# A change to a kernel

A Trainium2 kernel in raw Bass. Each change is traced through the code before it is run; then its result is given, and at the end why.

## The inputs

From the reference program:

~~~python
D_MODEL = 1024
BATCH = 1
SEQ = 128
DEPTH = 2
DEC_BATCH = 1
DEC_SEQ = 256
PAST_LEN = 128
GRID_W = 64
N_MIXERS = 2
N_HYENA_LAYERS = (DEPTH + 1) // 2
N_ATTN_LAYERS = DEPTH // 2
SHORT_CONV = 3
FILTER_HIDDEN = 64
N_BANDS = 16
POS_EMB_DIM = 1 + 2 * N_BANDS
DECAY_TARGET = 1e-2
FAST_DECAY_PCT = 0.3
SLOW_DECAY_PCT = 1.5
N_HEADS = 16
HEAD_DIM = D_MODEL // N_HEADS
WIN_ROWS = 8
WIN_COLS = 16
Q_BLOCK = 128
N_GROUPS = 4
EXPERTS_PER_GROUP = 4
N_EXPERTS = N_GROUPS * EXPERTS_PER_GROUP
TOP_K = 2
D_EXPERT = 512
DEEPNORM_ALPHA = (2 * DEPTH) ** 0.25
DEEPNORM_BETA = (8 * DEPTH) ** -0.25
LN_EPS = 1e-5
kernel_name = 'hybrid_hyena_natten_hmoe_diffusion_step'
~~~

The reference program's inputs, by name, type and shape:

~~~text
x_prompt: float32 [1, 128, 1024]
x_sample: float32 [1, 256, 1024]
cache_k: float32 [1, 1, 16, 128, 64]
cache_v: float32 [1, 1, 16, 128, 64]
c: float32 [1, 1024]
c_ctx: float32 [1024]
w_ada: float32 [2, 1024, 6144]
b_ada: float32 [2, 6144]
ln_g: float32 [2, 2, 1024]
ln_b: float32 [2, 2, 1024]
hy_w_in: float32 [1, 1024, 3072]
hy_b_in: float32 [1, 3072]
hy_conv_w: float32 [1, 3, 3072]
hy_conv_b: float32 [1, 3072]
hy_f_w1: float32 [1, 33, 64]
hy_f_b1: float32 [1, 64]
hy_f_w2: float32 [1, 64, 64]
hy_f_b2: float32 [1, 64]
hy_f_w3: float32 [1, 64, 2048]
hy_f_freq: float32 [1, 64]
hy_decay: float32 [1, 2048]
hy_d: float32 [1, 1024]
hy_w_out: float32 [1, 1024, 1024]
hy_b_out: float32 [1, 1024]
na_w_qkv: float32 [1, 1024, 3072]
na_b_qkv: float32 [1, 3072]
na_rpb: float32 [1, 16, 15, 31]
na_w_out: float32 [1, 1024, 1024]
na_b_out: float32 [1, 1024]
moe_w_group: float32 [2, 1024, 4]
moe_b_group: float32 [2, 4]
moe_w_expert: float32 [2, 1024, 16]
moe_b_expert: float32 [2, 16]
moe_w_up: float32 [2, 16, 1024, 1024]
moe_w_down: float32 [2, 16, 512, 1024]
~~~

## The kernel

This version passes the check below. Parts that the changes do not touch are left out, as marked.

~~~python
import itertools
import math
from contextlib import ExitStack
import numpy as np
import concourse.bass as bass
from concourse import mybir
D = 1024
KT = D // 128
PROMPT, SAMPLE = 128, 256
TOK = PROMPT + SAMPLE
TT = TOK // 128
COND = [0, 1, 1]
DEPTH = 2
HEADS, DH = 16, 64
PAST = 128
GRID_W, ROWS, WIN_ROWS, WIN_COLS = 64, SAMPLE // 64, 8, 16
PAIRS = HEADS // 2
# ... lines 18 to 43 left out
W_AT, W_SLOT, W_COUNT, W_PREV = {}, [], [], []
def place_weights():
    free, held, last, loads = list(range(RING)), [], {}, {}
    for name in LOAD_ORDER:
        n = PIECES.get(name, 1)
        W_AT[name] = len(W_SLOT)
# ... lines 50 to 67 left out
def ending(l):
    return [(f"out{l}_00", 1), (f"out{l}_01", 1), (f"out{l}_10", 1), (f"xf{l}_0", 2), (f"out{l}_11", 1), (f"logit{l}_0", 1), (f"tok{l}_0", 2),
            (f"out{l}_20", 1), (f"xf{l}_1", 2), (f"out{l}_21", 1), (f"logit{l}_1", 1), (f"tok{l}_1", 2),
            (f"gf{l}", 1), (f"xf{l}_2", 2), (f"logit{l}_2", 1), (f"tok{l}_2", 2), (f"rank{l}", 1)]
G_AT = {}
_at = 0
for _name, _n in [("mlp0", 1), ("decay0", 1), ("decay1", 1), ("mlp1", 1), ("decay2", 1), ("decay3", 1),
                  ("cond0", 1), ("filt0", 4), ("cond0_sum", 1), ("cond1", 1), ("filt1", 4), ("cond1_sum", 1),
                  ("cond2", 1), ("filt2", 4), ("cond2_sum", 1), ("cond3", 1), ("cond3_sum", 1), ("xm0", 8),
                  *[p for s in range(IN_W) for p in ((f"in_{s}", 4), *([(f"filtK{q}", 4) for q in range(3)] if s == 0 else []))
                    if s < 5],
# ... lines 79 to 91 stand in the diff
            shift = bank - G_AT[fixed] % 8
    return (g + shift) % 8
V_ADA, V_CC, V_CS, V_BQK = 0, 96, 104, 112
V_BIN, V_CW, V_CB = 128, 152, 224
V_LNG, V_LNB = 248, 280
V_COLS = 312
# ... lines 98 to 174 left out
def build(nc, A, y_prompt, y_sample, new_k, new_v):
# ... lines 176 to 180 left out
    with ctx:
        origin = (nc.sbuf_base + 31) // 32 * 32
        def at(name, shape, offset, dt=f32):
            return nc.alloc_sbuf_tensor_at(name, shape, dt, offset=origin + offset)
        RA = RING * 16384
        RX0 = RA + 12288 + 12384
        RTOK = RX0 + 12384
        RK = RTOK + 12288
        RM = RK + 24576
# ... lines 190 to 193 left out
        hT = at("hT", [128, KT, TOK], RA)
# ... lines 195 to 204 left out
        Y = at("Y", [128, 3, 2, D], RA)
        kT = at("kT", [128, KT, TOK], RA + 12288)
# ... lines 207 to 209 left out
        dabs = at("dabs", [128, 2 * D], RX0)
# ... lines 211 to 213 left out
        tok = at("tok", [128, TT, D], RTOK)
        fw3 = at("fw3", [128, D], RTOK)
# ... lines 216 to 228 left out
        decay = at("decay", [128, 3, 2 * D], RK)
        K = at("K", [128, 3, 2, D], RK)
        rows = at("rows", [128, 2, D], RK)
        row_beta = at("row_beta", [128, D], RA + 12288)
        rows_moe = at("rows_moe", [128, 3, D], RK + 8192)
        PT = at("PT", [128, 2, 2, 384], RK)
        bm = at("bm", [128, 3, 2, 384], RK + 6144)
        vctx = at("vctx", [128, D], RK + 15360)
# ... lines 237 to 244 stand in the diff
        Lg = at("Lg", [128, TT, 20], RM + 768)
        ohg = at("ohg", [128, TT, 4], RM + 1024)
        o1 = at("o1", [128, TT, 4], RM + 1088)
        o2 = at("o2", [128, TT, 4], RM + 1152)
# ... lines 249 to 259 left out
        order_key, order_rank, order_at, base_new = (at(n, [128, EXPERTS], RM + 3520 + 64 * i)
                                                     for i, n in enumerate(("order_key", "order_rank", "order_at", "base_new")))
# ... lines 262 to 285 left out
        ohk = at("ohk", [128, TOK], RM + 13312)
        arow_at = [at("arow0", [128, 2, 512], RS + 12288 + 4096), at("arow1", [128, 2, 512], RS + 12288)]
        ytmp = [at("tmp", [128, 2, 512], RM + 10240), at("ytmp1", [128, 2, 512], RS + 12288 + 4096)]
        tmp = ytmp[0]
# ... lines 290 to 295 stand in the diff
        first = at("first", [128, V_COLS + 136], o); o += 4 * V_COLS + 544
        VT, ident, cols = first[:, 0:V_COLS], first[:, V_COLS:V_COLS + 128], first[:, V_COLS + 128:V_COLS + 136]
        mod = [at(f"mod{l}", [128, 48, 2], o + 384 * l) for l in range(2)]; o += 768
        scond = at("scond", [128, KT, 32], o); o += 1024
# ... lines 300 to 307 left out
        ps = [ctx.enter_context(nc.psum_tensor(f"bank{i}", [128, 512], f32)) for i in range(8)]
# ... lines 309 to 312 left out
        group_ready = sem("group_ready")
        evacuated = [sem(f"evacuated{b}") for b in range(8)]
        first_in, x_in, filt_in, rows_in, rows_moe_in, moe_in, att_in, dft_in, skip_in, skip_ready = (
            sem(n) for n in ("first_in", "x_in", "filt_in", "rows_in", "rows_moe_in", "moe_in", "att_in", "dft_in", "skip_in", "skip_ready"))
        scond_ready, mod_ready, scond_zero = sem("scond_ready"), sem("mod_ready"), sem("scond_zero")
# ... lines 318 to 335 left out
        s_ready, max_ready, p_ready, rden_ready, t_ready, pv_done, o_evac, bias_in, pad_ready = (
            sem(n) for n in ("s_ready", "max_ready", "p_ready", "rden_ready", "t_ready", "pv_done", "o_evac",
                             "bias_in", "pad_ready"))
        pt_ready = [sem(f"pt_ready{i}") for i in range(2)]
        scaled = [sem(f"scaled{i}") for i in range(2)]
        bias_in = [sem(f"bias_in{i}") for i in range(3)]
        kv_out = sem("kv_out")
# ... lines 343 to 361 left out
        def w_view(i, k, n):
            return ring[W_SLOT[i]][:, :].rearrange("p (k n) -> p k n", k=k)
        def cond_rows(l):
            return ring[W_SLOT[W_AT[f"sb{l}"]]]
        def summand(q, c):
            return cond_rows(0)[:, 3 * D:4 * D] if c == 0 else w_view(W_AT["dot0_9"], 4, D)[:, q, :]
# ... lines 368 to 371 left out
        def wait_weights(eng, i):
            eng.wait_ge(w_loaded[W_SLOT[i]], 16 * W_COUNT[i])
        def wait_group(eng, g):
            eng.wait_ge(group_ready, g + 1)
        def wait_evacuated(eng, g):
            eng.wait_ge(evacuated[g % 8], g // 8 + 1)
        def wait_all_evacuated(eng, end):
            for g in range(end - 8, end):
                wait_evacuated(eng, g)
        @block.sync
        def _(sp):
            def last_group(j):
                for seg, _, _ in COND_SEG:
                    if j == W_AT[seg]:
                        return G_AT[seg]
                for l in range(DEPTH):
                    if 0 <= j - W_AT[f"out{l}"] < OUT_W:
                        return G_AT[f"out{l}_2{j - W_AT[f'out{l}']}"]
                for s in range(IN_W):
                    if j == W_AT[f"in_{s}"]:
# ... lines 392 to 398 stand in the diff
                    return
                for l in range(DEPTH):
                    m = W_AT[f"moe{l}"]
                    if m <= j < m + MOE_W:
                        sp.wait_ge(expert_done[l], (j - m) // 3 + 1)
                        return
                    if j == W_AT[f"sb{l}"]:
# ... lines 406 to 408 left out
                    for r, n in enumerate(DOTS[l]):
                        if j == W_AT[f"dot{l}_{n}"]:
# ... lines 411 to 415 left out
                sp.wait_ge(group_ready, last_group(j) + 1)
            def load(i, src, k):
                wait_slot_free(i)
                sp.dma_start(w_view(i, k, 4096 // k), src.rearrange("(k p) n -> p k n", p=128)
                             ).then_inc(w_loaded[W_SLOT[i]], 16)
            def load_biases():
                sp.wait_ge(ln_done, TT * 2)
                sp.wait_ge(rows_landed, 1)
                for m in range(2 * PAIRS):
                    if m >= 3:
                        sp.wait_ge(max_ready, 2 * (PAIRS + m - 2))
                    sp.dma_start(bm[:, m % 3, :, 0:SAMPLE], A["na_bias"][m]).then_inc(bias_in[m % 3], 16)
            def experts(l):
                up, down = A["moe_w_up"][l], A["moe_w_down"][l]
                first = W_AT[f"moe{l}"]
                def piece(i, src):
                    sp.dma_start(w_view(i, 4, 1024), src.rearrange("o (k p) n -> p (o k) n", p=128)
# ... lines 433 to 441 left out
                for i in range(MOE_W):
# ... lines 443 to 456 left out
                    elif i == RING or i == RING + 1:
                        sp.wait_ge(group_ready, G_AT[f"out{l}_21"] + 1)
                        if l == 1:
                            sp.wait_ge(kv_out, 32)
                    elif i == RING + 2:
                        sp.wait_ge(group_ready, G_AT[f"tok{l}_2"] + 2)
# ... lines 463 to 471 left out
            def rows_after_experts(l):
                sp.wait_ge(expert_done[l], EXPERTS - 1)
                for src, r in ((A["ln_g"][l, 1], 1), (A["ln_b"][l, 1], 2)):
                    sp.dma_start(rows_moe[:, r, :], bass.AP(src.tensor, src.offset, [[0, 128], [1, D]])).then_inc(rows_moe_in, 16)
# ... lines 476 to 503 left out
            sp.dma_start(dabs[0:1, :], bass.AP(A["hy_decay"].tensor, A["hy_decay"].offset, [[0, 1], [1, 2 * D]])).then_inc(dabs_in, 16)
            for d in range(2):
                sp.dma_start(fw3[d * FH:(d + 1) * FH, :], A["hy_f_w3"][0][:, d * D:(d + 1) * D]).then_inc(filt_in, 16)
# ... lines 507 to 512 left out
            for name in LOAD_ORDER[LOAD_ORDER.index("in_0"):LOAD_ORDER.index("out0")]:
                load_named(name)
                if name == "in_0":
                    sp.dma_start(dft[:], A["k_dft"]).then_inc(dft_in, 16)
                    sp.wait_ge(group_ready, G_AT["decay3"] + 1)
                    sp.dma_start(skip[0:1, :], bass.AP(A["hy_d"].tensor, A["hy_d"].offset, [[D, 1], [1, D]])).then_inc(skip_in, 16)
# ... lines 519 to 543 left out
        def _(pool):
# ... lines 545 to 584 left out
            def load_rows(l, bias):
                row_to_all(rows[:, 0, :], bias, D).then_inc(rows_in, 16)
                row_to_all(rows[:, 1, :], A["ln_g"][l, 0], D).then_inc(rows_in, 16)
            def load_beta(l):
                row_to_all(row_beta[:], A["ln_b"][l, 0], D).then_inc(rows_in, 16)
            def moe_side(l):
# ... lines 591 to 601 left out
                for t in range(TT):
                    for h in range(2):
                        wait_evacuated(pool, G_AT[f"tok{l}_{t}"] + h)
# ... lines 605 to 609 left out
                def picks_link(ins):
                    ins.then_inc(S["picks_step"], 1)
# ... lines 612 to 636 left out
                pool.wait_ge(evacuated[G_AT[f"gf{l}"] % 8], G_AT[f"gf{l}"] // 8 + 1)
# ... lines 638 to 645 left out
            pool.wait_ge(group_ready, G_AT["inv"] + KT)
# ... lines 647 to 650 left out
            pool.dma_start(kctxT[:], A["cache_kT"].rearrange("(k p) t -> p k t", p=128)).then_inc(att_in, 16)
            pool.dma_start(vctx[:].rearrange("t (h d) -> t h d", d=DH),
                           A["cache_v"][0, 0].rearrange("h t d -> t h d")).then_inc(att_in, 16)
            row_to_all(bv[:], A["na_b_qkv"][:, 2 * D:3 * D], D).then_inc(att_in, 16)
            pool.wait_ge(rows_landed, 1)
            nc.gpsimd.memset(bm[:, :, :, SAMPLE:], 0.0).then_inc(pad_ready, 1)
# ... lines 657 to 663 stand in the diff
            load_rows(1, A["na_b_out"])
            load_beta(1)
            moe_side(1)
            pool.wait_ge(rows_moe_in, 64)
# ... lines 668 to 671 left out
                pool.wait_ge(prompt_scaled, h + 1)
                nc.gpsimd.tensor_tensor(x[:, 0, hs], x[:, 0, hs], rows_moe[:, 2, hs], ALU.add).then_inc(prompt_done, 1)
        @block.tensor
        def _(pe):
# ... lines 676 to 681 stand in the diff
            def cond_rows_of(k):
                name, l, n0 = COND_SEG[k]
                i = W_AT[name]
                out = bank(G_AT[name])
                wait_weights(pe, i)
                w = w_view(i, 8, 512)
                for j in range(KT):
                    q = slice(32 * (j % 4), 32 * (j % 4) + 32)
                    last = mm(out[q, :], scond[:, j, :], w[:, j, :], j < 4, j >= 4)
                last.then_inc(group_ready, 1)
            def cond_sum_of(k):
                name, l, n0 = COND_SEG[k]
                out = bank(G_AT[f"{name}_sum"])
                wait_evacuated(pe, G_AT[name])
                for f in range(4):
                    last = mm(out[:, 2 * f:2 * f + 2], arow_at[l][:, n0 % 2, f * 128:(f + 1) * 128], cond_sum[:])
                last.then_inc(group_ready, 1)
            def gates(name, l, first_col, conds=(0, 1)):
                for c in conds:
                    for h in range(2):
                        g = G_AT[name] + 2 * (c - conds[0]) + h
                        out = bank(g)
                        for j in range(4):
                            col = mod[l][:, first_col + 4 * h + j, c:c + 1]
                            last = mm(out[:, j * 128:(j + 1) * 128], col.to_broadcast([128, 128]), ident[:])
                        last.then_inc(group_ready, 1)
            def transpose_tiles(name, src, count):
                for j in range(count):
                    out = bank(G_AT[name] + j)
                    for t in range(TT):
                        last = nc.tensor.transpose(out[:, t * 128:(t + 1) * 128], src[:, t, j * 128:(j + 1) * 128], ident[:])
                    last.then_inc(group_ready, 1)
            def turn_tile(name, src, t):
                for h in range(2):
                    out = bank(G_AT[name] + h)
                    for j in range(4):
                        last = nc.tensor.transpose(out[:, j * 128:(j + 1) * 128], src(4 * h + j, t), ident[:])
                    last.then_inc(group_ready, 1)
            def x_block(j, t):
                return x[:, t, j * 128:(j + 1) * 128]
            def to_tokens(name, src):
                for t in range(TT):
                    for h in range(2):
# ... lines 725 to 727 left out
                        last.then_inc(group_ready, 1)
            pe.wait_ge(mlp_in, 16)
            mm(bank(G_AT["mlp0"])[0:FH, 0:TOK], fw1, feat).then_inc(group_ready, 1)
            pe.wait_ge(row_ready, 1)
            pe.wait_ge(ones_ready, 1)
            def spread_decay(c):
                mm(bank(G_AT[f"decay{c}"])[:, :], ones[:], dabs[0:1, 512 * c:512 * c + 512]).then_inc(group_ready, 1)
            def filter_taps(t):
                for h in range(2):
                    for d in range(2):
                        f = slice(d * FH, (d + 1) * FH)
                        mm(bank(G_AT[f"filt{t}"] + 2 * h + d)[:, :], mh2[f, t * 128:(t + 1) * 128],
                           fw3[f, h * 512:(h + 1) * 512]).then_inc(group_ready, 1)
# ... lines 741 to 743 left out
            mm(bank(G_AT["mlp1"])[:, 0:TOK], fw2, mh1[:]).then_inc(group_ready, 1)
# ... lines 745 to 761 left out
            def spectrum_into(out, q, h, cos_src, sin_src):
                cs = slice(h * 512, (h + 1) * 512)
                for r, src in enumerate((cos_src, sin_src)):
# ... lines 765 to 770 left out
                    last.then_inc(group_ready, 1)
            pe.wait_ge(x_in, 32)
            transpose_tiles("xm0", x, KT)
            for s in range(IN_W):
                i = W_AT[f"in_{s}"]
                w = w_view(i, 8, 512)
                if s == 0:
                    pe.wait_ge(in0_half, 16)
                    for k in range(KT):
# ... lines 780 to 782 left out
                        for f in range(4):
                            last = mm(bank(G_AT["in_0"] + f)[:, 0:TOK], w[:, k, f * 128:(f + 1) * 128], hT0[:, k, :], k == 0, k == KT - 1)
                            if k == KT - 1:
                                last.then_inc(group_ready, 1)
                else:
                    wait_weights(pe, i)
                for f in range(4 if s > 0 else 0):
# ... lines 790 to 792 left out
                    last.then_inc(group_ready, 1)
                if s == 0:
# ... lines 795 to 799 left out
                    for h in range(2):
                        cs = slice(h * 512, (h + 1) * 512)
                        for r, src in enumerate((hsum, hdif)):
                            for k in range(2):
                                mm(bank(G_AT[f"filtK{1 + h}"] + 2 * r + k)[:, :], (Cs, Ss)[r][:, k, 0:128], src[:, 1 + k, cs]
                                   ).then_inc(group_ready, 1)
# ... lines 806 to 824 left out
            def sample_back(j):
# ... lines 826 to 831 left out
                last.then_inc(group_ready, 1)
# ... lines 833 to 843 left out
            pe.wait_ge(mod_ready, 2)
            gates("gm0", 0, 16)
            wait_all_evacuated(pe, G_AT["out0_00"])
            def project_out(l, src):
                def half(t, h):
# ... lines 849 to 854 left out
                    last.then_inc(group_ready, 1)
                def turn(t):
                    for h in range(2):
# ... lines 858 to 861 left out
                        last.then_inc(group_ready, 1)
                def logits(t):
# ... lines 864 to 868 left out
                    last.then_inc(group_ready, 1)
# ... lines 870 to 885 left out
                pe.wait_ge(mod_ready, (3, 5)[l])
# ... lines 887 to 892 left out
                last.then_inc(group_ready, 1)
# ... lines 894 to 896 left out
            def moe(l):
# ... lines 898 to 901 left out
                wait_evacuated(pe, G_AT[f"tok{l}_1"] + 1)
# ... lines 903 to 915 left out
                last.then_inc(group_ready, 1)
                wait_evacuated(pe, G_AT[f"logit{l}_2"])
                for h in range(2):
                    wait_evacuated(pe, G_AT[f"tok{l}_2"] + h)
# ... lines 920 to 939 left out
                def expert(e, nb, base):
# ... lines 941 to 969 left out
                    mm(ps[0][0:2, 0:2], ident[:, 0:2], ident[:, 0:2]).then_inc(expert_done[l], 1)
# ... lines 971 to 994 left out
                for h in range(2):
                    last = mm(ps[6 + h][:, :], eye_alpha[:], x[:, 2, 512 * h:512 * h + 512], True, False)
# ... lines 997 to 1017 left out
            turn_tile("xm1_0", x_block, 0)
            pe.wait_ge(norm_done, 2 * TT + 4)
            turn_tile("xm1_1", x_block, 1)
            pe.wait_ge(norm_done, 2 * TT + 6)
            turn_tile("xm1_2", x_block, 2)
# ... lines 1023 to 1025 left out
            for s in range(4):
                i = W_AT[f"qkv_{s}"]
                wait_weights(pe, i)
                w = w_view(i, 8, 512)
                for f in range(4):
                    out = bank(G_AT["qk"] + 4 * s + f)
# ... lines 1032 to 1062 stand in the diff
                    for i in range(2):
                        last = mm(S[i][:, 0:PROMPT], q[i], kT[d[i], j, 0:PROMPT])
                else:
                    for i in range(2):
                        mm(S[i][:, 0:SAMPLE], q[i], kT[d[i], j, PROMPT:TOK])
                    for i in range(2):
                        last = mm(S[i][:, SAMPLE:SAMPLE + PAST], q[i], kctxT[d[i], j, :])
                last.then_inc(s_ready, 1)
            def flip(u):
                pe.wait_ge(scaled[0], u + 1)
# ... lines 1073 to 1081 stand in the diff
            def weigh(u):
                t, j = divmod(u, PAIRS)
                quad = u // 4
# ... lines 1085 to 1091 stand in the diff
                        hs = slice((2 * j + i) * DH, (2 * j + i + 1) * DH)
# ... lines 1093 to 1104 stand in the diff
            moe(1)
        @block.scalar
        def _(act):
            act.wait_ge(first_in, 16)
# ... lines 1109 to 1111 left out
            def cond_rows_copied(k):
# ... lines 1113 to 1115 left out
                nc.scalar.activation(arow_at[l][:, n0 % 2, :], ps[bank_of(g)][:, :], ACT.Copy).then_inc(evacuated[g % 8], 1)
            def cond_sum_copied(k):
# ... lines 1118 to 1120 left out
                nc.scalar.activation(mod[l][:, 4 * n0:4 * n0 + 4, :].rearrange("p f c -> p (f c)"), ps[bank_of(g)][:, 0:8],
                                     ACT.Copy).then_inc(evacuated[g % 8], 1)
            def decays(t):
                nc.scalar.activation(decay[:, t, :], dabs[:], ACT.Exp, scale=cols[:, t:t + 1]).then_inc(decay_ready, 1)
# ... lines 1125 to 1141 left out
            def condition_rows(l):
                wait_weights(act, W_AT[f"sb{l}"])
                both = cond_rows(l)[:, 0:2 * D]
                nc.scalar.activation(both, both, ACT.Silu).then_inc(sb_ready, 1)
            def spectrum_copied(q, r, h, g):
                wait_group(act, g)
                nc.scalar.activation(K[:, q, r, h * 512:(h + 1) * 512], ps[bank_of(g)][:, :], ACT.Copy).then_inc(evacuated[g % 8], 1)
            def modulate_odd(name, l, shift, scale, dst=hT):
                for j in range(1, KT, 2):
# ... lines 1151 to 1155 left out
                    last.then_inc(evacuated[g % 8], 1)
            act.wait_ge(mod_ready, 1)
# ... lines 1158 to 1161 left out
            def middle_tap(n):
                wait_evacuated(act, G_AT[f"in_{n // 4}"] + n % 4)
                before = acc_before(n)
                if before is not None and before < 2 * KT:
                    act.wait_ge(z_used, before + 1)
                elif before is not None:
                    act.wait_ge(u_ready, before - 2 * KT + 1)
# ... lines 1169 to 1176 left out
            for n in range(24):
# ... lines 1178 to 1184 left out
                last.then_inc(evacuated[g % 8], 1)
# ... lines 1186 to 1201 left out
            for n in range(6):
                g = G_AT["ut"] + n
                wait_group(act, g)
                nc.scalar.activation(tok[:, n // 2, (n % 2) * 512:(n % 2 + 1) * 512], ps[bank_of(g)][:, :], ACT.Copy
                                     ).then_inc(evacuated[g % 8], 1)
# ... lines 1207 to 1215 left out
            def center_tile(n, t):
                act.wait_ge(mean_ready, TT * n + t + 1)
                spans = [(x[:, t, hs], hs) for hs in (slice(0, 512), slice(512, 1024))] if n % 2 == 0 else bank_spans(t)
                for i, (src, cs) in enumerate(spans):
                    ins = nc.scalar.activation(x[:, t, cs], src, ACT.Identity, bias=sd[:, 2, t:t + 1], scale=sd[:, 0, t:t + 1])
                    if len(spans) == 2 or i % 2 == 1:
                        ins.then_inc(norm_done, 1)
            def modulate_upper(name, l, shift, scale, t):
# ... lines 1224 to 1229 left out
                last.then_inc(evacuated[g % 8], 1)
            def rows_of(l, t):
                for h in range(2):
                    g = G_AT[f"tok{l}_{t}"] + h
                    wait_group(act, g)
                    nc.scalar.activation(tok[:, t, :].rearrange("a (j m p) -> a m j p", j=4, m=KT)[:, 4 * h:4 * h + 4, :, :],
                                         ps[bank_of(g)][:, :].rearrange("a (m j p) -> a m j p", m=4, j=4), ACT.Copy
                                         ).then_inc(evacuated[g % 8], 1)
            def moe(l):
# ... lines 1239 to 1248 left out
                nc.scalar.activation(gate_s[:].rearrange("p c n -> p (c n)"), ps[bank_of(g)][:, :], ACT.Copy).then_inc(evacuated[g % 8], 1)
                nc.scalar.activation(eye_alpha[:], ident[:], ACT.Copy, scale=ALPHA).then_inc(eye_ready, 1)
# ... lines 1251 to 1253 left out
                nc.scalar.activation(ex[:], ex[:], ACT.Exp).then_inc(ex_done, 1)
                act.wait_ge(spread_ready, 2 * l + 1)
                for k in range(2):
                    nc.scalar.activation(wk_all[:, k, :], ps[6 + k][:, 0:TOK], ACT.Copy).then_inc(spread_evac, 1)
# ... lines 1258 to 1260 left out
                def result(g):
                    act.wait_ge(S["y_ready"], g + 1)
                    act.wait_ge(S["yg_ready"], g * 2 + 2)
                    nc.scalar.activation(ysb[:], ps[1][:, 0:256], ACT.Copy).then_inc(S["ysb_ready"], 1)
                act.wait_ge(spread_ready, 2 * l + 2)
                for k in range(2):
                    nc.scalar.activation(pos_all[:, k, :], ps[6 + k][:, 0:TOK], ACT.Copy).then_inc(spread_evac, 1)
# ... lines 1268 to 1293 left out
                if l == 0:
                    act.wait_ge(mod_ready, 4)
                    modulate_upper("xm1_1", 1, 0, 8, 1)
                    modulate_upper("xm1_2", 1, 0, 8, 2)
                for b in range(2):
                    act.wait_ge(S[f"rows{b}_in"], ((total >> 1) + 1) * 16)
                nc.scalar.activation(sd[:, 1, 0:1], credit[:, 7:8], ACT.Copy).then_inc(rows_landed, 1)
            act.wait_ge(eps_ready, 1)
            act.wait_ge(mod_ready, 2)
            moe(0)
            condition_rows(1)
            for j in range(KT):
                g = G_AT["qk"] + KT + j
# ... lines 1307 to 1324 stand in the diff
                    m = slice(2 * u + i, 2 * u + i + 1)
                    act.wait_ge(max_ready, 2 * u + i + 1)
# ... lines 1327 to 1333 stand in the diff
                                                   scale=-1.0, accum_out=den[:, m])
                    ins.then_inc(p_ready, 1)
            def turned(u):
                n = 128 if u < PAIRS else 384
# ... lines 1338 to 1348 stand in the diff
            act.wait_ge(kv_out, 32)
        @block.vector
        def _(dve):
            v = nc.vector
            steps = [0]
            def link(ins):
                steps[0] += 1
                ins.then_inc(dve_step, 1)
# ... lines 1357 to 1361 left out
            v.tensor_reduce(cond_sum[:], ident[:].rearrange("p (j m) -> p m j", m=32)[:, 0:2, :], AX, ALU.add
# ... lines 1363 to 1378 left out
            def dot_row(l, r):
                p, q = divmod(r, 4)
                n = DOTS[l][p]
                i = W_AT[f"dot{l}_{n}"]
# ... lines 1383 to 1387 left out
                for c in range(2):
                    ins = v.tensor_tensor_reduce(scratch, w_view(i, 4, D)[:, q, :], cond_rows(l)[:, c * D:(c + 1) * D], 1.0, 0.0,
                                                 ALU.mult, ALU.add, mod[l][:, 4 * n + q, c:c + 1])
                    if q == 3 and c == 1:
                        ins.then_inc(dot_done, 1)
# ... lines 1393 to 1404 left out
            for n in range(2):
# ... lines 1406 to 1409 left out
                v.tensor_scalar(arg, ps[bank_of(g)][p, 0:TOK], fcol[p, n:n + 1], fcol[p, 2:3], ALU.add, ALU.mult
                                ).then_inc(evacuated[g % 8], 1)
# ... lines 1412 to 1417 left out
                for c in (2 * n, 2 * n + 1):
                    g = G_AT[f"decay{c}"]
                    wait_group(dve, g)
                    v.tensor_copy(dabs[:, 512 * c:512 * c + 512], ps[bank_of(g)][:, :]).then_inc(evacuated[g % 8], 1)
            for t in range(TT):
                dve.wait_ge(decay_ready, t + 1)
                for h in range(2):
# ... lines 1425 to 1429 left out
                    for d in range(2):
                        wait_group(dve, g + d)
                        v.tensor_tensor(ftmp[n % 2][:, d, :], ps[bank_of(g + d)][:, :],
                                        decay[:, t, d * D + h * 512:d * D + (h + 1) * 512], ALU.mult
                                        ).then_inc(evacuated[(g + d) % 8], 1)
# ... lines 1435 to 1441 left out
            def sample_spectrum(h):
                hs = slice(h * 512, (h + 1) * 512)
                for r in range(2):
# ... lines 1445 to 1449 left out
                    v.tensor_tensor(odd, a, b, ALU.subtract).then_inc(evacuated[g % 8], 1)
            cond_done(0, 0, 16, G_AT["cond3_sum"] + 1)
            v.memset(credit[:, 3:4], 0.0).then_inc(mod_ready, 1)
            def gates(name):
                for n in range(4):
                    g = G_AT[name] + n
                    wait_group(dve, g)
                    v.tensor_copy(gate[:, n // 2, (n % 2) * 512:(n % 2 + 1) * 512], ps[bank_of(g)][:, :]).then_inc(evacuated[g % 8], 1)
            def modulate_even(name, l, shift, scale, dst=hT):
                for j in range(0, KT, 2):
# ... lines 1460 to 1464 left out
                    last.then_inc(evacuated[g % 8], 1)
            dve.wait_ge(mod_ready, 1)
# ... lines 1467 to 1492 left out
            for n in range(6):
# ... lines 1494 to 1503 left out
                v.tensor_tensor(Y[:, q, 1, hs], uc[:, :], K[:, q, 1, hs], ALU.mult).then_inc(evacuated[gc % 8], 1)
                dve.wait_ge(evacuated[gc % 8], gc // 8 + 1)
                v.tensor_tensor(ytmp[n % 2][:, 1, :], us[:, :], K[:, q, 0, hs], ALU.mult).then_inc(evacuated[(gc + 1) % 8], 1)
# ... lines 1507 to 1520 left out
            v.memset(credit[:, 4:5], 0.0).then_inc(mod_ready, 1)
            dve.wait_ge(mod_ready, 2)
            cond_done(0, 40, 48, None)
            v.memset(credit[:, 4:5], 0.0).then_inc(mod_ready, 1)
            for j in range(KT):
# ... lines 1526 to 1528 left out
                v.tensor_tensor(yT[:, j, PROMPT:].rearrange("p (m s) -> p s m", s=2),
                                ps[bank_of(g)][:, PROMPT:TOK].rearrange("p (s m) -> p s m", s=2),
                                x0T[:, j, PROMPT + 2:PROMPT + 2 + SAMPLE].rearrange("p (m s) -> p s m", s=2), ALU.mult
                                ).then_inc(evacuated[g % 8], 1)
# ... lines 1533 to 1545 left out
            def modulate_lower(name, l, shift, scale, t, half=0):
# ... lines 1547 to 1553 left out
                last.then_inc(evacuated[g % 8], 1)
            def add_logits(l, t):
# ... lines 1556 to 1558 left out
                ins = v.tensor_tensor(Lg[:, t, :], ps[bank_of(g)][:, 0:20], br[:], ALU.add)
                ins.then_inc(evacuated[g % 8], 1)
                dve.wait_ge(evacuated[g % 8], g // 8 + 1)
            def residual(l):
# ... lines 1563 to 1573 left out
                def add_projection(t):
                    for h in range(OUT_W):
# ... lines 1576 to 1578 left out
                        v.tensor_tensor(tmp[:, h, :], ps[bank_of(g)][:, :], gate[:, COND[t], hs], ALU.mult).then_inc(evacuated[g % 8], 1)
# ... lines 1580 to 1602 left out
            def moe(l):
# ... lines 1604 to 1642 left out
                v.scalar_tensor_tensor(out=pos[:], in0=nbase[:, 16:32].unsqueeze(1).to_broadcast([128, TT, 16]),
                                       scalar=float(SLOT_TOK), in1=rk, op0=ALU.mult, op1=ALU.add).then_inc(evacuated[g % 8], 1)
# ... lines 1645 to 1654 left out
                def turned(src):
                    v.transpose(xgT[:].rearrange("p m s -> p (m s)"), src).then_inc(S["xgT_ready"], 1)
# ... lines 1657 to 1737 left out
                for t in range(TT):
                    spans = bank_spans(t)
                    for i, (src, _) in enumerate(spans):
# ... lines 1741 to 1745 left out
                if l == 0:
                    cond_done(1, 0, 16, G_AT["cond8_sum"] + 1)
                    v.memset(credit[:, 4:5], 0.0).then_inc(mod_ready, 1)
# ... lines 1749 to 1751 left out
            modulate_lower("xm1_0", 1, 0, 8, 0)
            modulate_lower("xm1_0", 1, 0, 8, 0, 1)
            modulate_lower("xm1_1", 1, 0, 8, 1)
            modulate_lower("xm1_2", 1, 0, 8, 2)
# ... lines 1756 to 1760 left out
            for j in range(KT):
                g = G_AT["qk"] + j
                wait_group(dve, g)
                v.tensor_scalar(qT[:, j, :], ps[bank_of(g)][:, 0:TOK], VT[:, V_BQK + j:V_BQK + j + 1], DH ** -0.5,
                                ALU.add, ALU.mult).then_inc(evacuated[g % 8], 1)
                for r in (2 * j, 2 * j + 1):
                    dot_row(1, r)
            for r in range(2 * KT, DOT_ROWS[1]):
                dot_row(1, r)
# ... lines 1770 to 1796 stand in the diff
                                                     ALU.add, ALU.min, m)
                    ins.then_inc(max_ready, 1)
            def reciprocals(u):
# ... lines 1800 to 1826 stand in the diff
            moe(1)
            dve.wait_ge(rows_moe_in, 64)
            for src, hs in bank_spans(2):
                link(v.scalar_tensor_tensor(out=x[:, 2, hs], in0=src, scalar=mv[:, 2, 0:1], in1=rows_moe[:, 1, hs],
# ... lines 1831 to 1847 left out
_OUTS = [("y_prompt", (1, PROMPT, D)), ("y_sample", (1, SAMPLE, D)),
         ("new_k", (1, 1, HEADS, PROMPT, DH)), ("new_v", (1, 1, HEADS, PROMPT, DH))]
def kernel(**inputs):
# ... lines 1851 to 1855 left out
    arrays["cache_kT"] = np.ascontiguousarray(arrays.pop("cache_k")[0, 0].transpose(0, 2, 1).reshape(D, PAST))
# ... lines 1857 to 1867 left out
~~~

## The check

Each version is built for the chip and then run in the instruction-level simulator with its race detector on. The run must end, and the outputs must be finite and agree with the reference within bounds. A version can fail by a data race, a semaphore race, a deadlock, NaN or inf, wrong values, a read of memory that it has not written, or a refusal by the build. The simulator fills memory that was never written with NaN and refuses most reads of bytes that still belong to an earlier tile. The race detector takes semaphore waits and drains, with what follows from them, as order. Queue order serves between TensorE's matmuls and transposes, except in the row-tile case below; on another engine it does not order a compute instruction's write after an earlier compute instruction's read, whatever the distance. It also counts as data races, when nothing orders them, two engines on one PSUM bank and 32-partition quadrant, reads included; two matmuls from different row tiles of one tiling mode into one bank and quadrant; and two Pool instructions in which different Q7 cores both read or both write the same 16 partitions, the cores being counted from each operand's start partition. A wait on an engine's compute instruction covers its earlier compute instructions. Most reads of SBUF or PSUM bytes last written under another tensor's name are refused, padding included.

## Change 1, to the kernel above

~~~diff
--- before.py
+++ after.py
@@ -79,13 +79,19 @@
                   ("cond4", 1), ("in_5", 4), ("cond4_sum", 1), ("cond5", 1),
                   ("ut", 6), ("cond5_sum", 1), ("cond6", 1), *[(f"dft{n}", 2) for n in range(6)], ("cond6_sum", 1),
                   ("inv", 8), ("gm0", 4), *ending(0),
-                  ("cond7", 1), ("cond8", 1), ("cond7_sum", 1), ("cond8_sum", 1), ("xm1_0", 2), ("xm1_1", 2), ("xm1_2", 2), ("qk", 16), ("v", 6), ("kctx", 2), ("gm1a", 2), ("gm1b", 2), *ending(1)]:
+                  ("cond7", 1), ("cond8", 1), ("cond7_sum", 1), ("cond8_sum", 1), ("xm1_0", 2), ("xm1_1", 2), ("xm1_2", 2), ("qk", 16),
+                  ("v_00", 1), ("v_10", 1), ("kctx", 2), ("v_01", 1), ("gm1a", 2), ("v_02", 1), ("v_11", 1), ("v_12", 1), ("gm1b", 2),
+                  *ending(1)]:
     G_AT[_name] = _at
     _at += _n
 APART = {G_AT[f"cond{k}{part}"]: k - 7 for k in (7, 8) for part in ("", "_sum")}
+V_ORDER = [(0, 0), (1, 0), (0, 1), (0, 2), (1, 1), (1, 2)]
+SIDE_AT, SIDE_END, SIDE_BANKS = G_AT["v_00"], G_AT["out1_00"], (2, 3, 5)
 def bank_of(g):
     if g in APART:
         return APART[g]
+    if SIDE_AT <= g < SIDE_END:
+        return SIDE_BANKS[(g - SIDE_AT) % 3]
     shift = 0
     for first, fixed, bank in (("out0_00", "xf0_2", 4), ("xm1_0", "xm1_0", 0), ("out1_00", "xf1_2", 4)):
         if g >= G_AT[first]:
@@ -237,8 +243,8 @@
         dft = at("dft", [128, DFT_COLS], RM)
         kctxT = at("kctxT", [128, KT, 128], RM)
         P = at("P", [128, 3, 2, 384], RM + 4096)
+        Pp = at("Pp", [128, 3, 2, 128], RM + 4096)
         nmax = at("nmax", [128, 48], RM + 13312)
-        bv = at("bv", [128, D], RM + 8192)
         kst = at("kst", [128, D], RK + 20480)
         wr = at("wr", [128, KT, 20], RM)
         br = at("br", [128, 20], RM + 640)
@@ -290,6 +296,7 @@
         o = RS
         x = at("x", [128, TT, D], o); o += 12288
         gate = at("gate", [128, 2, D], o)
+        bv = at("bv", [128, D], o + 4096)
         gate_s = at("gate_s", [128, 2, 256], o + 4096)
         yg = at("yg", [128, 2, 256], o + 6144)
         skip = at("skip", [128, D], o); o += 8192
@@ -392,7 +399,7 @@
                         return G_AT[f"in_{s}"] + 3
                 for s in range(QKV_W):
                     if j == W_AT[f"qkv_{s}"]:
-                        return G_AT["qk"] + 4 * s + 3 if s < 4 else G_AT["v"] + TT * (s - 4) + TT - 1
+                        return G_AT["qk"] + 4 * s + 3 if s < 4 else G_AT[f"v_{s - 4}2"]
             def wait_slot_free(i):
                 j = W_PREV[i]
                 if j is None:
@@ -657,7 +664,7 @@
             for u in range(TT * PAIRS):
                 n = 128 if u < PAIRS else 384
                 pool.wait_ge(rden_ready, u + 1)
-                p = P[:, u % 3, 0, 0:n]
+                p = Pp[:, u % 3, 0, :] if u < PAIRS else P[:, u % 3, 0, 0:n]
                 nc.gpsimd.tensor_scalar_mul(p, p, den[:, 2 * u:2 * u + 1]).then_inc(scaled[0], 1)
             pool.wait_ge(o_evac, 6)
             pool.wait_ge(kv_out, 32)
@@ -676,6 +683,12 @@
             def bank(g):
                 if g >= 8:
                     wait_evacuated(pe, g - 8)
+                if SIDE_AT + 3 <= g < SIDE_END:
+                    wait_evacuated(pe, g - 3)
+                elif SIDE_AT <= g < SIDE_END:
+                    for before in range(SIDE_AT - 8, SIDE_AT):
+                        if bank_of(before) == bank_of(g):
+                            wait_evacuated(pe, before)
                 return ps[bank_of(g)]
             def mm(out, lhsT, rhs, first=True, last=True):
                 return nc.tensor.matmul(out, lhsT, rhs, start=first, stop=last)
@@ -1032,31 +1045,26 @@
                     for k in range(KT):
                         last = mm(out[:, 0:TOK], w[:, k, f * 128:(f + 1) * 128], hT[:, k, :], k == 0, k == KT - 1)
                     last.then_inc(group_ready, 1)
-            for h in range(2):
-                i = W_AT[f"qkv_{4 + h}"]
-                wait_weights(pe, i)
-                w = w_view(i, 8, 512)
-                for t in range(TT):
-                    out = bank(G_AT["v"] + TT * h + t)
-                    for k in range(KT):
-                        last = mm(out[:, :], hT[:, k, t * 128:(t + 1) * 128], w[:, k, :], k == 0, k == KT - 1)
+            def new_keys():
+                for h in range(2):
+                    out = bank(G_AT["kctx"] + h)
+                    for j in range(4):
+                        last = nc.tensor.transpose(out[:, j * 128:(j + 1) * 128], kT[:, 4 * h + j, 0:128], ident[:])
                     last.then_inc(group_ready, 1)
-            for h in range(2):
-                out = bank(G_AT["kctx"] + h)
-                for j in range(4):
-                    last = nc.tensor.transpose(out[:, j * 128:(j + 1) * 128], kT[:, 4 * h + j, 0:128], ident[:])
-                last.then_inc(group_ready, 1)
-            pe.wait_ge(mod_ready, 5)
-            gates("gm1a", 1, 16, (0,))
-            gates("gm1b", 1, 16, (1,))
-            wait_all_evacuated(pe, G_AT["out1_00"])
-            pe.wait_ge(att_in, 48)
             units = TT * PAIRS
             def scores(u):
                 t, j = divmod(u, PAIRS)
-                if u >= 2:
-                    pe.wait_ge(p_ready if u - 2 < PAIRS else max_ready, 2 * (u - 1))
-                S = [ps[2 * (u % 2) + i] for i in range(2)]
+                if u == 0:
+                    wait_all_evacuated(pe, SIDE_AT)
+                elif u <= PAIRS:
+                    pe.wait_ge(p_ready, 2 * u)
+                elif u >= PAIRS + 2:
+                    pe.wait_ge(max_ready, 2 * (u - 1))
+                if u == PAIRS:
+                    pe.wait_ge(att_in, 48)
+                if u == PAIRS + 1:
+                    wait_all_evacuated(pe, SIDE_END)
+                S = [ps[2 * (u % 2) + i] if t > 0 else ps[i] for i in range(2)]
                 d = [slice(DH * i, DH * i + DH) for i in range(2)]
                 q = [qT[d[i], j, t * 128:(t + 1) * 128] for i in range(2)]
                 if t == 0:
@@ -1073,9 +1081,12 @@
                 pe.wait_ge(scaled[1], u + 1)
                 if u >= 1:
                     pe.wait_ge(pt_ready[0], u)
-                    pe.wait_ge(pt_ready[1], u)
+                if u > PAIRS:
+                    pe.wait_ge(pt_ready[1], u - PAIRS)
                 for i in range(2):
-                    for c in range(1 if u < PAIRS else 3):
+                    if u < PAIRS:
+                        last = nc.tensor.transpose(ps[4][:, i * 128:(i + 1) * 128], Pp[:, u % 3, i, :], ident[:])
+                    for c in range(0 if u < PAIRS else 3):
                         cs = slice(c * 128, (c + 1) * 128)
                         last = nc.tensor.transpose(ps[4 + i][:, cs], P[:, u % 3, i, cs], ident[:])
                 last.then_inc(t_ready, 1)
@@ -1085,7 +1096,10 @@
                 if u % 4 == 0 and quad >= 2:
                     pe.wait_ge(o_evac, quad - 1)
                 pe.wait_ge(pt_ready[0], u + 1)
-                pe.wait_ge(pt_ready[1], u + 1)
+                if u >= PAIRS:
+                    pe.wait_ge(pt_ready[1], u + 1 - PAIRS)
+                if t == 0:
+                    wait_evacuated(pe, G_AT[f"v_{j // 4}0"])
                 values = [tok[:, 0, :]] if t == 0 else [tok[:, 1, :], tok[:, 2, :], vctx[:, :]]
                 for c, val in enumerate(values):
                     for i in range(2):
@@ -1093,12 +1107,38 @@
                         last = mm(ps[6 + quad % 2][DH * i:DH * i + DH, (u % 4) * 128:(u % 4 + 1) * 128], val[:, hs],
                                   PT[:, u % 2, i, c * 128:(c + 1) * 128], c == 0, c == len(values) - 1)
                 last.then_inc(pv_done, 1)
-            for n in range(units + 3):
+            for s in range(len(V_ORDER) * KT):
+                h, t = V_ORDER[s // KT]
+                k = s % KT
+                n = (s - 6) // 4
+                if s == 2 * KT:
+                    new_keys()
+                if s == 3 * KT:
+                    pe.wait_ge(mod_ready, 5)
+                    gates("gm1a", 1, 16, (0,))
+                if s >= 6 and s % 4 == 2:
+                    if n < PAIRS:
+                        scores(n)
+                    if 0 <= n - 2 < PAIRS:
+                        weigh(n - 2)
+                if s >= 12 and s % 4 == 0 and n - 1 < PAIRS:
+                    flip(n - 1)
+                if s == 44:
+                    scores(PAIRS)
+                if k == 0:
+                    i = W_AT[f"qkv_{4 + h}"]
+                    out = bank(G_AT[f"v_{h}{t}"])
+                    wait_weights(pe, i)
+                last = mm(out[:, :], hT[:, k, t * 128:(t + 1) * 128], w_view(i, 8, 512)[:, k, :], k == 0, k == KT - 1)
+                if k == KT - 1:
+                    last.then_inc(group_ready, 1)
+            gates("gm1b", 1, 16, (1,))
+            for n in range(PAIRS + 1, units + 3):
                 if n < units:
                     scores(n)
-                if 0 <= n - 2 < units:
+                if PAIRS <= n - 2 < units:
                     flip(n - 2)
-                if 0 <= n - 3 < units:
+                if PAIRS <= n - 3 < units:
                     weigh(n - 3)
             pe.wait_ge(o_evac, 6)
             project_out(1, qT)
@@ -1307,18 +1347,25 @@
                 wait_group(act, g)
                 nc.scalar.activation(kT[:, j, :], ps[bank_of(g)][:, 0:TOK], ACT.Identity,
                                      bias=VT[:, V_BQK + KT + j:V_BQK + KT + j + 1]).then_inc(evacuated[g % 8], 1)
-            for g in (G_AT["v"], G_AT["v"] + TT):
-                wait_evacuated(act, g)
-            act.dma_start(new_v[0, 0].rearrange("h t d -> t h d"), tok[:, 0, :].rearrange("t (h d) -> t h d", d=DH)
-                          ).then_inc(kv_out, 16)
-            for h in range(2):
-                g = G_AT["kctx"] + h
-                wait_group(act, g)
-                nc.scalar.activation(kst[:, h * 512:(h + 1) * 512], ps[bank_of(g)][:, :], ACT.Copy).then_inc(evacuated[g % 8], 1)
-            for h in range(2):
-                wait_evacuated(act, G_AT["kctx"] + h)
-            act.dma_start(new_k[0, 0].rearrange("h t d -> t h d"), kst[:].rearrange("t (h d) -> t h d", d=DH)
-                          ).then_inc(kv_out, 16)
+            def keys_out():
+                for h in range(2):
+                    g = G_AT["kctx"] + h
+                    wait_group(act, g)
+                    nc.scalar.activation(kst[:, h * 512:(h + 1) * 512], ps[bank_of(g)][:, :], ACT.Copy).then_inc(evacuated[g % 8], 1)
+                for h in range(2):
+                    wait_evacuated(act, G_AT["kctx"] + h)
+                act.dma_start(new_k[0, 0].rearrange("h t d -> t h d"), kst[:].rearrange("t (h d) -> t h d", d=DH)
+                              ).then_inc(kv_out, 16)
+            def values_out():
+                for h in range(2):
+                    wait_evacuated(act, G_AT[f"v_{h}0"])
+                act.dma_start(new_v[0, 0].rearrange("h t d -> t h d"), tok[:, 0, :].rearrange("t (h d) -> t h d", d=DH)
+                              ).then_inc(kv_out, 16)
+            def gates_copied(name, c):
+                for h in range(2):
+                    g = G_AT[name] + h
+                    wait_group(act, g)
+                    nc.scalar.activation(gate[:, c, h * 512:(h + 1) * 512], ps[bank_of(g)][:, :], ACT.Copy).then_inc(evacuated[g % 8], 1)
             units = TT * PAIRS
             def exponentials(u):
                 for i in range(2):
@@ -1327,7 +1374,7 @@
                     if u < PAIRS:
                         if u >= 3 and i == 0:
                             act.wait_ge(t_ready, u - 2)
-                        ins = nc.scalar.activation(P[:, u % 3, i, 0:128], ps[2 * (u % 2) + i][:, 0:128], ACT.Exp,
+                        ins = nc.scalar.activation(Pp[:, u % 3, i, :], ps[i][:, 0:128], ACT.Exp,
                                                    bias=nmax[:, m], accum_out=den[:, m])
                     else:
                         ins = nc.scalar.activation(P[:, u % 3, i, :], P[:, u % 3, i, :], ACT.Exp, bias=nmax[:, m],
@@ -1338,11 +1385,29 @@
                 act.wait_ge(t_ready, u + 1)
                 if u >= 2:
                     act.wait_ge(pv_done, u - 1)
-                nc.scalar.activation(PT[:, u % 2, 0, 0:n], ps[4][:, 0:n], ACT.Copy).then_inc(pt_ready[0], 1)
-            for n in range(units + 2):
+                if u < PAIRS:
+                    nc.scalar.activation(PT[:, u % 2, :, 0:128], ps[4][:, 0:256].rearrange("p (i n) -> p i n", i=2), ACT.Copy
+                                         ).then_inc(pt_ready[0], 1)
+                else:
+                    nc.scalar.activation(PT[:, u % 2, 0, :], ps[4][:, 0:384], ACT.Copy).then_inc(pt_ready[0], 1)
+            for n in range(PAIRS + 1):
+                if n == 3:
+                    keys_out()
+                if n == 4:
+                    values_out()
+                if n == 5:
+                    gates_copied("gm1a", 0)
+                if n < PAIRS:
+                    exponentials(n)
+                if n >= 1:
+                    turned(n - 1)
+            exponentials(PAIRS)
+            wait_evacuated(act, G_AT["v_12"])
+            gates_copied("gm1b", 1)
+            for n in range(PAIRS + 1, units + 2):
                 if n < units:
                     exponentials(n)
-                if n >= 2:
+                if n - 2 >= PAIRS:
                     turned(n - 2)
             act.wait_ge(mod_ready, 5)
             moe(1)
@@ -1770,27 +1835,22 @@
             cond_done(1, 16, 48, None)
             v.memset(credit[:, 4:5], 0.0).then_inc(mod_ready, 1)
             dve.wait_ge(att_in, 48)
-            for n in range(6):
-                g = G_AT["v"] + n
-                h, t = divmod(n, TT)
+            def values(n):
+                h, t = V_ORDER[n]
+                g = G_AT[f"v_{h}{t}"]
                 hs = slice(h * 512, (h + 1) * 512)
                 wait_group(dve, g)
                 v.tensor_tensor(tok[:, t, hs], ps[bank_of(g)][:, :], bv[:, hs], ALU.add).then_inc(evacuated[g % 8], 1)
-            for c, name in enumerate(("gm1a", "gm1b")):
-                for h in range(2):
-                    g = G_AT[name] + h
-                    wait_group(dve, g)
-                    v.tensor_copy(gate[:, c, h * 512:(h + 1) * 512], ps[bank_of(g)][:, :]).then_inc(evacuated[g % 8], 1)
             units = TT * PAIRS
             def maximum(u):
                 dve.wait_ge(s_ready, u + 1)
                 for i in range(2):
-                    S, m = ps[2 * (u % 2) + i], nmax[:, 2 * u + i:2 * u + i + 1]
+                    S, m = ps[2 * (u % 2) + i] if u >= PAIRS else ps[i], nmax[:, 2 * u + i:2 * u + i + 1]
                     if u < PAIRS:
                         ins = v.reduce_max(m, S[:, 0:PROMPT], AX, negate=True)
                     else:
                         if i == 0:
-                            dve.wait_ge(t_ready, u - 2)
+                            dve.wait_ge(t_ready, max(PAIRS, u - 2))
                             dve.wait_ge(bias_in[(u - PAIRS) % 3], 16 * ((u - PAIRS) // 3 + 1))
                             dve.wait_ge(pad_ready, 1)
                         ins = v.tensor_tensor_reduce(P[:, u % 3, i, :], S[:, 0:384], bm[:, (u - PAIRS) % 3, i, :], -1.0, 3.0e38,
@@ -1800,27 +1860,38 @@
                 dve.wait_ge(p_ready, 2 * u + 2)
                 v.reciprocal(den[:, 2 * u:2 * u + 2], den[:, 2 * u:2 * u + 2]).then_inc(rden_ready, 1)
                 dve.wait_ge(rden_ready, u + 1)
-                p = P[:, u % 3, 1, 0:128 if u < PAIRS else 384]
+                p = Pp[:, u % 3, 1, :] if u < PAIRS else P[:, u % 3, 1, :]
                 v.tensor_scalar_mul(p, p, den[:, 2 * u + 1:2 * u + 2]).then_inc(scaled[1], 1)
             def turned(u):
                 n = 128 if u < PAIRS else 384
                 dve.wait_ge(t_ready, u + 1)
                 if u >= 2:
                     dve.wait_ge(pv_done, u - 1)
-                v.tensor_copy(PT[:, u % 2, 1, 0:n], ps[5][:, 0:n]).then_inc(pt_ready[1], 1)
+                v.tensor_copy(PT[:, u % 2, 1, :], ps[5][:, 0:384]).then_inc(pt_ready[1], 1)
             def heads_out(w):
                 t, half = divmod(w, 2)
                 dve.wait_ge(pv_done, 4 * w + 4)
                 v.tensor_copy(qT[:, 4 * half:4 * half + 4, t * 128:(t + 1) * 128],
                               ps[6 + w % 2][:, :].rearrange("p (j n) -> p j n", j=4)).then_inc(o_evac, 1)
-            for n in range(units + 4):
+            for n in range(11):
+                if n < PAIRS:
+                    maximum(n)
+                    reciprocals(n)
+                if n == 10:
+                    maximum(PAIRS)
+                if n % 2 == 0:
+                    values(n // 2)
+                if n == 5 or n == 9:
+                    heads_out(n // 4 - 1)
+            reciprocals(PAIRS)
+            for n in range(PAIRS + 1, units + 4):
                 if n < units:
                     maximum(n)
-                if 0 <= n - 1 < units:
+                if PAIRS < n - 1 < units:
                     reciprocals(n - 1)
-                if 0 <= n - 2 < units:
+                if PAIRS <= n - 2 < units:
                     turned(n - 2)
-                if n >= 4 and n % 4 == 3:
+                if n >= 12 and n % 4 == 3:
                     heads_out(n // 4 - 1)
             dve.wait_ge(o_evac, 6)
             residual(1)
~~~

### Trace

1. Hunks in order.
- Group table: v, kctx and gm1 reordered; `bank_of` sends the range from `v_00` to `out1_00` through `SIDE_BANKS` (2, 3, 5).
- `Pp` added at RM+4096, on P's bytes; `bv` moved from RM+8192 to o+4096, which is `gate[:, 1]`, `gate_s` and `yg`.
- `last_group` for qkv_4 and qkv_5 becomes `v_02` and `v_12`.
- Pool scales `Pp` for u<8.
- `bank()` gets extra waits.
- PE: v matmuls interleaved with prompt units 0–7; scores in banks 0/1, both flips in bank 4.
- ACT: output DMAs and gate copies become functions inside the unit loop; prompt PT is one copy.
- DVE: `values`, new loop, later `turned` only for u>=8.

2. Are the group numbers consistent? Old 6+2+4=12 groups, new 1+1+2+1+2+1+1+1+2=12, so later numbers stand. With S=`SIDE_AT`: v_00=S, v_10=S+1, kctx=S+2,3, v_01=S+4, gm1a=S+5,6, v_02=S+7, v_11=S+8, v_12=S+9, gm1b=S+10,11. `group_ready` is a count, so PE must issue in this order: `V_ORDER` gives v_00, v_10; s=16 `new_keys()`, then v_01; s=24 gm1a, then v_02, v_11, v_12, then gm1b. It agrees.

3. Bank reuse in the side range. Banks run 2,3,5 repeating: S+3 (bank 2) waits S, S+4 (3) waits S+1, and so on through `wait_evacuated(pe, g - 3)`. The first three wait for the qk group that held the bank; the last eight qk groups have eight distinct banks. The `g - 8` wait remains for all, so increments of each `evacuated[g % 8]` stay one after another, though ACT and DVE now alternate. No ambiguous increment appears.

4. Banks 0, 1, 4, 6, 7 on first use: `scores(0)` does `wait_all_evacuated(pe, SIDE_AT)`, which also covers qT and kT. scores(u) for u=1..8 waits `p_ready` 2u, so exponentials of u-1 have read both banks, and its maxima precede them. scores(9), the first on banks 2/3, waits all through `SIDE_END`, which includes gm1b; flip(8), the first attention write to bank 5, follows it. scores(10) waits `max_ready` 18, that is unit 8. In prompt flips ps[4] is read by ACT alone, and flip(u) waits `pt_ready[0]` u. Row tiles i=0 and i=1 keep separate banks.

5. PE schedule by hand. scores(u) at s=6+4u (6..34), flip(u) at s=12+4u (12..40), weigh(u) at s=14+4u (14..42), scores(8) at 44. Every unit 0–7 occurs once.

6. Deadlock in the first trips? s=6 scores(0); DVE maximum(0), ACT exp(0), DVE reciprocals(0), then values(0), whose v_00 closes at s=7. s=10 scores(1) needs p_ready 2. s=12 flip(0) needs both scaled 1. s=14 scores(2) needs exp(1); weigh(0) needs ACT turned(0), after exp(1), and v_00 evacuated. At s=16 kctx1 waits v_00; v_01 waits v_10, which is values(1) at DVE n=2, after maximum(2) (scores at 14) and exp(2). ACT n=3 `keys_out` needs kctx, issued at 16, before exp(3), needed at s=22. These run.

7. Middle and last trips. s=24: gm1a waits kctx (ACT n=3); v_02 waits v_01, values(2) at DVE n=4, needing scores(4) at s=22 and exp(4). ACT n=4 `values_out` needs v_10 only; n=5 needs gm1a from 24. s=32: v_11 waits gm1a's first, ACT n=5. heads_out(0) at DVE n=5 needs pv_done 4 (s=26). s=40: v_12 waits gm1a's second. heads_out(1) at n=9 needs pv_done 8 (s=42). maximum(8) needs s=44 and t_ready 8 (s=40). values(5) needs s=47, with no PE wait after 44. gm1b waits v_02 and v_11, both earlier. ACT exp(8) then copies gm1b, releasing scores(9). It terminates.

8. Sample loop. n=10: flip(8) needs scaled 9 from `reciprocals(PAIRS)` before the loop. n=11: flip(9) needs `pt_ready[1]` 1, DVE turned(8) at n=10; weigh(8) needs o_evac 1. n=15 heads_out(2) needs pv_done 12 (PE n=14). Last: DVE n=27 heads_out(5) needs pv_done 24, weigh(23) at n=26. Counts agree, `pt_ready[1]` offset included.

9. Pp against P. Pp covers 3072 bytes, exactly P slot 0. Unit 8 takes slot 2, untouched by Pp. Unit 9 takes slot 0: `max(PAIRS, u - 2)` waits t_ready 8, after all Pp flips and hence both scalings. P slots are fully written by DVE (384 columns) before ACT or Pool reads, so no foreign-name read. exp(3) on Pp slot 0 waits t_ready 1. Old `bv` lay in P slots 1–2; the move removes that overlap.

10. PT: ACT writes both heads, columns 0:128, and the 256-column source splits as i×128 to match. DVE turned(8) overwrites after pv_done 7, when weigh(6) has read it. fp32 and ACT reading PSUM are legal operands.

11. bv and gate. ACT writes `gate[:, 1]` after `wait_evacuated(act, G_AT["v_12"])`, the last bv read. The DVE residual reads gate written by ACT; the order runs gm1b evacuated → scores(9) → s_ready 10 → maximum(9). The bv load must follow layer 0's uses of gate[:,1], gate_s and yg. The Pool wait before it is in lines left out; vctx, issued earlier on Pool, overlaps rows_moe rows 1 and 2, which are loaded after the experts, so a late wait is suggested though not shown.

12. Removed waits: `att_in` moved to scores(8), while DVE still waits 48 before the first value; `mod_ready` 5 is at s=24, set by DVE before its loop; `wait_all_evacuated` is in scores(9). tok rows 1 and 2 are covered there, row 0 by the `v_{j // 4}0` wait.

13. Weights: qkv_4 lives to s=31 with qkv_5 from s=8. Could a layer-1 dot piece reuse one of their slots? DVE needs all dots before maximum(0), and PE needs maxima before freeing qkv_4, so that would hang. LOAD_ORDER and `place_weights` are left out; nothing printed shows such a reuse.

14. Every printed count and order closes. The riskiest new access is bv on gate's bytes, closed on the later side by the v_12 wait; the leftovers are the unseen Pool wait (race) and the ring placement (hang). The forecast is a pass.

Verdict before the run: it passes the check (chance of passing: 77 in 100).

### Result

The version passed the check. It also gave the right result on a Trainium2 chip.

## Why change 1 passed

A near version failed with a data race:

~~~text
PsumBankConflict: PSUM bank conflict (core 0): Activation READ(bank4) and the earlier DVE READ(bank4) both use PSUM bank 4, partitions 0-31, and nothing orders them: the earlier instruction is DVE instruction #844 and engine Activation is only synchronized with DVE instructions through #841.
Prior Instruction I-9326 : DVE TensorCopy wait:S[t_ready]>=1 out=[dt.float32@PT_91_set+384:[[1536, 128], [1, 128]]] in=[dt.float32@bank4_set+128:[[512, 128], [1, 128]]]  update:S[pt_ready1]++1
[cut]
~~~

From that version to this one:

~~~diff
--- before.py
+++ after.py
@@ -1082,5 +1082,6 @@
                 if u >= 1:
                     pe.wait_ge(pt_ready[0], u)
-                    pe.wait_ge(pt_ready[1], u)
+                if u > PAIRS:
+                    pe.wait_ge(pt_ready[1], u - PAIRS)
                 for i in range(2):
                     if u < PAIRS:
@@ -1096,5 +1097,6 @@
                     pe.wait_ge(o_evac, quad - 1)
                 pe.wait_ge(pt_ready[0], u + 1)
-                pe.wait_ge(pt_ready[1], u + 1)
+                if u >= PAIRS:
+                    pe.wait_ge(pt_ready[1], u + 1 - PAIRS)
                 if t == 0:
                     wait_evacuated(pe, G_AT[f"v_{j // 4}0"])
@@ -1384,5 +1386,9 @@
                 if u >= 2:
                     act.wait_ge(pv_done, u - 1)
-                nc.scalar.activation(PT[:, u % 2, 0, 0:n], ps[4][:, 0:n], ACT.Copy).then_inc(pt_ready[0], 1)
+                if u < PAIRS:
+                    nc.scalar.activation(PT[:, u % 2, :, 0:128], ps[4][:, 0:256].rearrange("p (i n) -> p i n", i=2), ACT.Copy
+                                         ).then_inc(pt_ready[0], 1)
+                else:
+                    nc.scalar.activation(PT[:, u % 2, 0, :], ps[4][:, 0:384], ACT.Copy).then_inc(pt_ready[0], 1)
             for n in range(PAIRS + 1):
                 if n == 3:
@@ -1392,7 +1398,9 @@
                 if n == 5:
                     gates_copied("gm1a", 0)
-                exponentials(n)
+                if n < PAIRS:
+                    exponentials(n)
                 if n >= 1:
                     turned(n - 1)
+            exponentials(PAIRS)
             wait_evacuated(act, G_AT["v_12"])
             gates_copied("gm1b", 1)
@@ -1860,5 +1868,5 @@
                 if u >= 2:
                     dve.wait_ge(pv_done, u - 1)
-                v.tensor_copy(PT[:, u % 2, 1, 0:n], ps[4][:, 128:256] if u < PAIRS else ps[5][:, 0:n]).then_inc(pt_ready[1], 1)
+                v.tensor_copy(PT[:, u % 2, 1, :], ps[5][:, 0:384]).then_inc(pt_ready[1], 1)
             def heads_out(w):
                 t, half = divmod(w, 2)
@@ -1874,6 +1882,4 @@
                 if n % 2 == 0:
                     values(n // 2)
-                if 1 <= n <= PAIRS:
-                    turned(n - 1)
                 if n == 5 or n == 9:
                     heads_out(n // 4 - 1)
~~~

The place most likely to break was prompt-unit evacuation. `flip` now puts both heads of a prompt unit into bank 4, so its reader had to change too. One ACT instruction, reading `ps[4][:, 0:256]`, now copies both heads. DVE's `turned` is called only from unit 8 on and reads `ps[5]`. The PE waits follow: `pt_ready[0]` alone guards prompt units, and `pt_ready[1]` is offset by `PAIRS`.

The near version split bank 4. ACT read columns 0:128, while DVE read `ps[4][:, 128:256] if u < PAIRS else ps[5][:, 0:n]`. For unit 0 both waited only for the same `t_ready`. The message names I-9326, a TensorCopy from `bank4_set+128` to `PT+384` after `t_ready>=1`. That is unit 0's second head, conflicting with an Activation read of bank 4. In the starting kernel the heads lay in banks 4 and 5, so separate banks protected the two readers.

The deciding rule stands in the check's statement, the message and the Trainium skill's PSUM page: two engines must not access one bank and quadrant at once, reads and disjoint columns included. That page reports corrupted reads and an error on trn2. The near version on a chip: not run.

The trace in hindsight. Step 4 decided it with "ps[4] is read by ACT alone", supported by step 10's single copy of 256 columns.

Step 1 is false in "gate copies become functions inside the unit loop": only `gates_copied("gm1a", 0)` is inside; `gm1b` is copied after that loop and `exponentials(PAIRS)`. Steps 7 and 11 use the right place. Step 7's "needs v_10 only" is also inexact: `values_out` waits for v_00 too, which DVE evacuates earlier, so nothing changes. The other recounted numbers hold: 48 v steps, scores at 6 to 34, flips at 12 to 40, weighs at 14 to 42, 3072 bytes for `Pp`.

Step 11 (the Pool wait before the `bv` load) and step 13 (ring slots) rested on left-out lines. The pass settles both for the checker: no race, no hang.

To carry over. When a change packs two transposes into one PSUM bank, list every engine that reads that bank: disjoint columns do not separate two engines, so use one reader or order the readers, and recount the waits on the semaphore whose increments were dropped.
